# A change to a kernel

A Trainium2 kernel in raw Bass. Each change is traced through the code before it is run; then its result is given, and at the end why.

## The inputs

From the reference program:

~~~python
D_MODEL = 1024
BATCH = 1
SEQ = 256
DEPTH = 2
GRID_W = 64
CTX_LEN = 256
EPS = 1e-6
ROPE_BASE = 10000.0
QBLK = 128
HEAD_DIM = 64
SWA_HEADS = 4
SWA_KV_HEADS = 2
WINDOW = 128
DIFF_HEADS = 4
DIFF_QK_DIM = 32
DIFF_V_DIM = 64
MLA_HEADS = 4
MLA_Q_RANK = 192
MLA_KV_RANK = 128
MLA_NOPE = 64
MLA_ROPE = 32
MLA_V = 64
GDN_HEADS = 4
GDN_DK = 64
GDN_DV = 64
GDN_CONV = 5
GDN_CHUNK = 64
GDN_QKV = 2 * GDN_HEADS * GDN_DK + GDN_HEADS * GDN_DV
N_EXPERTS = 64
N_GROUPS = 8
TOPK_GROUPS = 4
TOP_K = 6
EXPERT_FF = 256
SHARED_FF = 256
ROUTED_SCALE = 2.5
MOE_BLOCK = 128
IN_SPLITS = (
    SWA_HEADS * HEAD_DIM,
    SWA_KV_HEADS * HEAD_DIM,
    SWA_KV_HEADS * HEAD_DIM,
    DIFF_HEADS * 2 * DIFF_QK_DIM,
    DIFF_HEADS * 2 * DIFF_QK_DIM,
    DIFF_HEADS * DIFF_V_DIM,
    MLA_Q_RANK,
    MLA_KV_RANK,
    MLA_ROPE,
    GDN_QKV,
    GDN_HEADS * GDN_DV,
    GDN_HEADS,
    GDN_HEADS,
    GDN_HEADS,
    GDN_HEADS,
)
IN_WIDTH = sum(IN_SPLITS)
~~~

The reference program's inputs, by name, type and shape:

~~~text
x: float32 [1, 256, 1024]
c: float32 [1, 1024]
ctx: float32 [1, 256, 1024]
c_ctx: float32 [1024]
w_ada: float32 [2, 1024, 6144]
b_ada: float32 [2, 6144]
norm1_g: float32 [2, 1024]
norm2_g: float32 [2, 1024]
w_in: float32 [2, 1024, 2672]
w_out: float32 [2, 1024, 1024]
swa_sinks: float32 [2, 4]
diff_lq1: float32 [2, 32]
diff_lk1: float32 [2, 32]
diff_lq2: float32 [2, 32]
diff_lk2: float32 [2, 32]
diff_norm_g: float32 [2, 64]
mla_q_norm_g: float32 [2, 192]
mla_kv_norm_g: float32 [2, 128]
mla_w_uq: float32 [2, 192, 384]
mla_w_ukv: float32 [2, 128, 512]
gdn_conv_w: float32 [2, 5, 768]
gdn_a_log_f: float32 [2, 4]
gdn_a_log_b: float32 [2, 4]
gdn_dt_bias_f: float32 [2, 4]
gdn_dt_bias_b: float32 [2, 4]
gdn_norm_g: float32 [2, 64]
moe_w_router: float32 [2, 1024, 64]
moe_bias: float32 [2, 64]
moe_w_gate: float32 [2, 64, 1024, 256]
moe_w_up: float32 [2, 64, 1024, 256]
moe_w_down: float32 [2, 64, 256, 1024]
shared_w_gate: float32 [2, 1024, 256]
shared_w_up: float32 [2, 1024, 256]
shared_w_down: float32 [2, 256, 1024]
final_norm_g: float32 [1024]
~~~

## The kernel

This version passes the check below. Parts that the changes do not touch are left out, as marked.

~~~python
from contextlib import ExitStack
import math
import numpy as np
import concourse.bass as bass
from concourse import mybir
from concourse.alu_op_type import AluOpType as ALU
ACT = mybir.ActivationFunctionType
AX = mybir.AxisListType
F32 = mybir.dt.float32
I32 = mybir.dt.int32
P = 128
D, KD = 1024, 1024 // P
SEQ = 256
T, NT, NLAT = 512, 4, 2
DEPTH = 2
# ... lines 16 to 20 left out
SLOT = KD * 768
# ... lines 22 to 102 left out
class Steps:
# ... lines 104 to 113 left out
    def done(self, engine, step, layer, *at, by=1):
        name = self.name(engine, step, layer)
        self.count[name] = self.count.get(name, 0) + by
        key = (engine, step, layer, *at)
        assert key not in self.seen, key
        self.seen[key] = self.count[name]
        return self.sem(name), by
    def after(self, engine, step, layer, *at):
        name = self.name(engine, step, layer)
        value = self.known[(engine, step, layer, *at)] if self.known else 1
        return self.sem(name), value
LATE = [(0, j, h) for j in range(3, 8) for h in range(2)] + [(1, j, h) for j in range(8) for h in range(2)]
def ring_chunks():
    late = [(l, 'half', 2 * j + h, 4 + k % 2) for k, (l, j, h) in enumerate(LATE)]
    first = ([(0, 'ada', j, j) for j in range(3)] + [(0, 'in', 3, 0), (0, 'in', 0, 1)] + late[:8] + [(0, 'in', 1, 0)]
             + late[8:16] + [(0, 'in', 2, 1)] + late[16:24] + [(0, 'mla', 0, 0)] + late[24:]
             + [(0, 'out', 0, 1), (0, 'out', 1, 0), (0, 'router', 0, 2), (0, 'shared', 0, 1)])
    second = [(1, 'in', 3, 0), (1, 'in', 0, 1), (1, 'in', 1, 2), (1, 'in', 2, 0), (1, 'mla', 0, 1), (1, 'out', 0, 0), (1, 'out', 1, 1),
              (1, 'router', 0, 2), (1, 'shared', 0, 0)]
# ... lines 133 to 141 left out
def build(nc, io, out, known):
    with ExitStack() as ctx:
        st = Steps(nc, ctx, known)
        done, after = st.done, st.after
        def sb(name, n, parts=P, dt=F32):
# ... lines 147 to 152 stand in the diff
        h_t = sb('h_t', KD * T)
        rows = [sb(f'rows{l}', P) for l in range(DEPTH)]
        cols = [sb(f'cols{l}', 118) for l in range(DEPTH)]
        BCW = 192 + 128 + 64 + 64 + 4 + 64 + 128 + 16
        bc = [sb(f'bc{l}', BCW) for l in range(DEPTH)]
        mod = [sb(f'mod{l}', 96) for l in range(DEPTH)]
        amp = [sb(f'amp{l}', 32) for l in range(DEPTH)]
        small = sb('small', 128)
        cond = sb('cond', KD * 32)
        flags = sb('flags', DEPTH, dt=I32)
        ARENA = 21296
        arena = sb('arena', ARENA)
        bank = [ctx.enter_context(nc.psum_tensor(f'bank{b}', [P, 512], F32)) for b in range(8)]
        def C(name):
            return cst[:, CO[name][0]:CO[name][1]]
        def area(at, *dims, parts=P, dt=None):
            n = int(np.prod(dims))
            assert at + n <= ARENA, (at, n)
            v = arena[0:parts, at:at + n]
            if dt is not None:
                v = v.bitcast(dt)
            if len(dims) == 2:
                v = v.rearrange("p (a b) -> p a b", b=dims[1])
            if len(dims) == 3:
                v = v.rearrange("p (a b c) -> p a b c", b=dims[1], c=dims[2])
            return v, at + n
        ident, ones = C('ident'), C('ones')
# ... lines 180 to 187 left out
        DZ, at = area(0, NT, 272)
        GP, at_gdn = area(at, 6, 520)
        x_rows, _ = area(at_gdn, NT, D)
        AV, at = area(at_gdn, NT, 128)
        BV, at = area(at, NT, 256)
        QMT, at_pa = area(at, 4, T, parts=96)
        CC, _ = area(at, NT, 352)
        rstd_s, n_at = area(at, T)
        rstd_t, n_at = area(n_at, T)
        PA, at_pb = area(at_pa, NT, 384)
        QM, _ = area(at_pa, NT, 384)
        PX3, _ = area(at_pa, 3, 512)
        PB, at_qa = area(at_pb, NT, 512)
        KMT, _ = area(at_pb, 4, T, parts=96)
        DD, _ = area(at_pb, NT, 8, 64)
# ... lines 203 to 209 stand in the diff
        DSQ = ring[:, KD * 512:KD * 512 + NT * 4 * 64].rearrange("p (i n) -> p i n", n=64)
        DKT, at = area(at, 2, T)
        CV, _ = area(at, 6, T)
        PX = [PX3[:, q] for q in range(3)] + [area(at + 512, 512)[0]] + [ring[:, 2 * SLOT + 2048 + 512 * q:2 * SLOT + 2560 + 512 * q] for q in range(4)]
        CQT, at = area(at, 2, T, parts=96)
        CKT, at = area(at, T)
        KV, at = area(at, NT, 512)
# ... lines 217 to 222 stand in the diff
        RINV, at = area(at, NT, 16)
        ESINK, at = area(at, NT, 4)
        SST, at = area(at, NT, 4)
        GT, _ = area(NT * 272, NT, 768)
        at = at_gdn + 6 * T
        GQ, at = area(at, NT, 512, parts=64)
        GK, at = area(at, NT, 512, parts=64)
        at_w = at + 8 * NT * 8
        GA, at = area(ARENA - 256, NT, 8)
        GG, at = area(at, NT, 8)
        GB, at = area(at, NT, 8)
        GC, at = area(at, NT, 8)
        GN, at = area(at, NT, 8)
        GW, _ = area(at, NT * 8)
        GD, at = area(at, NT, 8)
        EG, at = area(at, NT, 8)
        EKD, at = area(at, NT, 8)
        BEG = GA
        QSQ = ring[:, 2 * SLOT:2 * SLOT + NT * 8 * 64].rearrange("p (i n) -> p i n", n=64)
        GSQ, _ = area(at_w, NT * 4, 64)
# ... lines 243 to 253 left out
        YT, _ = area(at_gdn, KD, T)
        WK, at = area(0, NT, 6)
        WS, at = area(at, NT)
        VT, at = (arena[0:NE, at:at + T], at + T)
        LST, at = (arena[0:NE, at:at + T], at + T)
        LEFT, at = area(at, 1)
        COLS = NE * (T // CAP + 1)
        KEYS, at = area(at, NE, parts=NE)
        PERM, at = area(at, NE, parts=NE)
        RANKC, at = area(at, 8, parts=NE)
        MASK, at = area(at, NT, NE)
        EID, at = area(at, NE, parts=1, dt=I32)
        CODI, at = (arena[:, at:at + COLS].bitcast(I32), at + COLS)
        TOKI, at = (arena[:, at:at + COLS].bitcast(I32), at + COLS)
        cix, at = (arena[:, at:at + 3].bitcast(I32), at + 3)
        tix, at = (arena[:, at:at + 3].bitcast(I32), at + 3)
        at_sh = at
        HR, _ = area(at_sh, NT, D)
        xg, at = area(at, 3, D)
        SH1, _ = area(at + 2 * T, 2, T)
        SH2, _ = area(at + 4 * T, 2, T)
        xgT, at = area(at, 2, D)
        sg, at = area(at, 2, FF)
        hh, at = area(at, 2, FF)
        hhT, at = area(at, 2, FF)
        extra_at, fifth_at = ARENA - SLOT, ARENA - 2 * SLOT
        assert at <= fifth_at, (at, fifth_at)
        rstd2_s, at = area(fifth_at, T)
        rstd2_t, at = area(at, T)
        LG, at = area(at, NT, 64)
        CH, at = area(at, NT, 64)
        TOP8, at = area(at, NT * 8, 8)
        GSC, at = area(at, NT, 8)
        GT8, at = area(at, NT, 8)
        GIX, at = area(at, NT, 8, dt=I32)
        GIF, at = area(at, NT, 8)
        GMK, at = area(at, NT, 8)
        OHG, at = area(at, NT * 4, 8)
        E8, at = area(at, NT, 8)
        EIX, at = area(at, NT, 8, dt=I32)
        EIF, at = area(at, NT, 8)
        OH, at = area(at, NT * 6, 64)
        OH2, at = area(at, NT * 6, 64)
        VC, at = area(at, NT, 64)
        SCORES, at = area(at, T)
        SHIFT, at = area(at, 2)
# ... lines 300 to 303 left out
        rows_at, at = area(at_sh, 12, D)
# ... lines 305 to 311 left out
        def chunk(l, kind, j=0):
            return slot(SLOT_OF[l, kind, j])
        def loaded(l, kind, j=0):
# ... lines 315 to 341 left out
        PIECES = [(0, 0, 384, [(PA, 0, 0, 256), (PA, 256, 256, 128)]),
# ... lines 343 to 391 left out
        def _(sp):
            def load_chunk(l, kind, j):
# ... lines 394 to 413 left out
                if kind == 'in':
                    src = io['w_in'][l].rearrange("(k p) n -> p k n", p=P)
# ... lines 416 to 439 left out
                                     'router': ('rt.logits', l, tiles(l) - 1), 'shared': ('sh.down', l, 7)}[kind])
            def load_expert(l, e, n, gu_sem, dn_sem):
# ... lines 442 to 444 left out
                sp.dma_start(gu[:, 0], w[0].rearrange("(p k) n -> p k n", k=KD)).then_inc(gu_sem, 16)
                sp.dma_start(gu[:, 1], w[1].rearrange("(p k) n -> p k n", k=KD)).then_inc(gu_sem, 16)
                sp.dma_start(dn, w[2].rearrange("(p k) n -> p k n", k=2)).then_inc(dn_sem, 16)
            def load_unit(l, u):
                unit, n0 = moe_units(l)[u], loads_of(l)[u]
                rows = [io[k][l] for k in ('moe_w_gate', 'moe_w_up', 'moe_w_down')]
                at_e = []
                for m, r in enumerate(unit):
# ... lines 453 to 455 left out
                    else:
                        e = sp.value_load(EID[0:1, r:r + 1], min_val=0, max_val=NE - 1)
                        at_e.append([w[bass.ds(e, 1)].rearrange("o a b -> (o a) b") for w in rows])
                    gu, _ = expert_views(expert_slot(l, n))
                    if n >= SLOTS:
                        sp.wait_ge(m_sem(l, 'up_done'), unit_of(l, n - SLOTS) + 1)
                    elif n == 4:
                        sp.wait_ge(*after('DVE', 'rt.wts', l))
                    elif n > 0:
                        sp.wait_ge(*freed(l, *EXPERT_AFTER[n]))
                    else:
                        sp.wait_ge(*after('DVE', 'gdn.end', l))
                    for g in range(2):
                        sp.dma_start(gu[:, g], at_e[m][g].rearrange("(p k) n -> p k n", k=KD)).then_inc(st.sem(f'gu{n % SLOTS}_loaded'), 16)
                for m, r in enumerate(unit):
                    n = n0 + m
                    _, dn = expert_views(expert_slot(l, n))
# ... lines 473 to 478 stand in the diff
                             ).then_inc(*done('DMA', 'x.rows', 0, s, by=16))
            load_rows(sp, 0)
            for j in range(3):
# ... lines 482 to 487 stand in the diff
                    load_unit(l, u)
                n_units, rounds = len(moe_units(l)), len(more_starts(l))
                sp.wait_ge(*after('DVE', 'rt.flag', l))
                with sp.If(sp.value_load(flags[0:1, l:l + 1], min_val=0, max_val=NE * CODES) > 0):
                    with sp.Fori(0, NE) as e:
                        sp.wait_ge(m_sem(l, 'down_done'), rounds * e + n_units)
                        load_expert(l, e, 0, m_sem(l, 'more_loaded'), m_sem(l, 'more_loaded'))
                    sp.wait_ge(m_sem(l, 'down_done'), NE * rounds + n_units)
# ... lines 496 to 540 left out
        def scan_bank(l, s, d, name):
            return 4 * d + scan_order(l, d).index((s, name)) % 4
# ... lines 543 to 577 left out
        TR = ([(lambda i, h=h: PA[:, i, P * h:P * h + P], QAT[:, h], P, 64 ** -0.5)
# ... lines 579 to 584 left out
        TM = ([(lambda i, h=h: QM[:, i, 96 * h:96 * h + 96], QMT[:, h], 96, 96 ** -0.5) for h in range(4)]
# ... lines 586 to 622 left out
        def _(pe):
            def mm(o, a, b, first=True, last=True):
                return pe.matmul(o, a, b, start=first, stop=last)
            def tr(o, a):
                return pe.transpose(o, a, ident[0:a.shape[0], 0:a.shape[0]])
            def wait(*step):
                pe.wait_ge(*after(*step))
            def stay_busy(b, n):
                for _ in range(n):
                    mm(bank[b][:], ident, cst[:, 0:512])
# ... lines 633 to 637 left out
            def modulate(j, b):
# ... lines 639 to 644 left out
                last.then_inc(*done('PE', 'mod.chunk', 0, j))
            def turn_modulation(j):
                wait('DVE', 'mod.rows', 0, j)
                for m in range(6):
                    q = 2 * (6 * j + m)
                    last = mm(bank[7][:, q:q + 2], RW[:, j % 2, P * m:P * m + P], C('fold'))
                last.then_inc(*done('PE', 'mod.turn', 0, j))
            def modulate_half(k):
                lw, j, h = LATE[k]
                pe.wait_ge(*loaded(lw, 'half', 2 * j + h))
                if k >= 1:
                    wait('ACT', 'mod.rows', *LATE[k - 1])
                w = kview(chunk(lw, 'half', 2 * j + h), 384)
                for q in range(KD):
# ... lines 659 to 671 stand in the diff
            wait('DMA', 'x.rows', 0, 1)
            for c in range(KD):
                if c == 7:
                    wait('DVE', 'start.cols', 0, 0)
# ... lines 676 to 678 left out
            for l in range(DEPTH):
# ... lines 680 to 684 left out
                if l == 0:
                    for j in range(3):
                        if j >= 2:
                            wait('DVE', 'mod.rows', 0, j - 2)
# ... lines 689 to 704 left out
                for u in range(UNITS):
                    if u >= 4:
                        wait(evac_engine(u), 'proj.out', l, u - 4)
                    if u < 6:
# ... lines 709 to 712 left out
                        for k in range(KD):
                            if u == 0:
                                wait('ACT', 'norm1.bias', l, k)
                            last = mm(bank[u % 4][:, 0:n], w[:, k, P * u:P * u + P], hT[:, k, 0:n], k == 0, k == KD - 1)
                        last.then_inc(*done('PE', 'proj.dqkv', l, u))
                    else:
                        pi, i = divmod(u - 6, NT)
                        j, a, _, _ = PIECES[pi]
# ... lines 721 to 726 left out
                                last = mm(bank[u % 4][:, x:y], hT[:, k, P * i:P * i + P], w[:, k, a + x:a + y], k == 0, k == KD - 1)
# ... lines 728 to 739 stand in the diff
                    if k == 0:
                        wait('DVE', 'rope.a.sum', l)
# ... lines 742 to 748 stand in the diff
                    if 4 <= k < 8:
                        u = (24, 25, 22, 23)[k - 4]
                        wait(evac_engine(u), 'proj.out', l, u)
                    if k == 7:
                        stay_busy(3, 4 if l == 0 else 6)
# ... lines 754 to 758 left out
                    for i in range(NT):
                        last = tr(bank[(k + 4) % 8][0:r, P * i:P * i + P], src(i))
# ... lines 761 to 793 left out
                for step in range(pairs + 3):
                    for u in (2 * step, 2 * step + 1):
                        if u < 2 * pairs:
                            q, k, _ = attention_map(*unit(u))
# ... lines 798 to 800 left out
                    for u in turned(step - 2):
                        if 0 <= u < 2 * pairs:
# ... lines 803 to 807 left out
                            if t >= 2:
                                wait(turned_by(t - 2), 'att.pt', l, t - 2)
# ... lines 810 to 815 stand in the diff
                            t = turn_no(u)
                            wait(turned_by(t), 'att.pt', l, t)
# ... lines 818 to 821 left out
                            for n, kt in enumerate(kts):
                                last = mm(o, PXT[:, t % 4, P * n:P * n + P], attention_map(i, m)[2](kt), n == 0, n == len(kts) - 1)
                            last.then_inc(*done('PE', 'att.pv', l, t))
                stay_busy(0, 2)
                wait('DVE', 'att.y', l, tiles(l) - 1, 1)
                wait('DVE', 'gate.g', l)
                for d in range(2):
                    mm(bank[0][:, 0:32].rearrange("p (i n) -> p i n", n=8)[:, :, 4 * d:4 * d + 4], C('le' if d == 0 else 'ge'),
# ... lines 830 to 842 left out
                for s, name in PE_SCAN:
# ... lines 844 to 848 left out
                    for d in range(2):
# ... lines 850 to 859 left out
                        for h in range(4):
                            for c in range(2):
# ... lines 862 to 882 left out
                                elif name in ('sn0', 'sn1'):
# ... lines 884 to 889 left out
                                else:
                                    x, y = {'kk': (k, k), 'qk': (q, k), 'b2': ('bt', 'b'), 'b2t': ('b', 'bt'),
                                            'z1': ('b2', 'z'), 'b4': ('b2t', 'b2'), 'b4t': ('b2', 'b2t'), 'z2': ('b4', 'z'),
                                            'b8': ('b4t', 'b4'), 'z3': ('b8', 'z'), 'm': ('z', 'n'), 'mt': ('n', 'z'),
                                            'm2t': ('m', 'mt')}[name]
                                    x, y = (v if not isinstance(v, str) else w[v][a, b] for v in (x, y))
                                    last = mm(o[a, b], x, y)
                        last.then_inc(*done('PE', 'scan.' + name, l, s, d))
                stay_busy(scan_bank(l, 3, 0, 'sn0'), 9 if l == 0 else 7)
                wait('DVE', 'gdn.end', l)
                wait('DVE', 'dif.gain', l)
                for c in range(KD):
                    if c >= 4:
# ... lines 903 to 918 left out
                pe.wait_ge(*loaded(l, 'router'))
                w = kview(chunk(l, 'router')[:, 0:KD * NE], NE)
                for k in range(KD):
                    wait('ACT', 'norm2.amp', l, k)
                    strip = slice(64 * (k % 2), 64 * (k % 2) + 64)
                    last = mm(bank[4][strip, 0:n_tok], w[:, k, :], hT[:, k, 0:n_tok], k < 2, k >= KD - 2)
                last.then_inc(*done('PE', 'rt.products', l))
                for k in range(KD):
                    strip = slice(64 * (k % 2), 64 * (k % 2) + 64)
# ... lines 928 to 933 left out
                last.then_inc(*done('PE', 'rt.logits', l, tiles(l) - 1))
# ... lines 935 to 937 left out
                def shared_up(f, g, k0=0, k1=KD):
                    for k in range(k0, k1):
                        if f == g == 0:
                            wait('ACT', 'norm2.bias', l, k)
# ... lines 942 to 1065 left out
                with pe.If(pe.value_load(flags[0:1, l:l + 1], min_val=0, max_val=NE * CODES) > 0):
# ... lines 1067 to 1070 left out
                    with pe.Fori(0, NE) as e:
                        for k in range(more):
# ... lines 1073 to 1077 left out
                            gu, _ = expert_views(expert_slot(l, 0))
# ... lines 1079 to 1092 left out
                for i in range(tiles(l)):
# ... lines 1094 to 1101 left out
                    last.then_inc(*done('PE', 'comb.turn', l, i))
# ... lines 1103 to 1106 left out
                wait('DVE', 'comb.x', l, tiles(l) - 1, KD - 1)
            stay_busy(4, 7)
            wait('DVE', 'fin.scale', 0, KD - 1)
            for i in range(NLAT):
                for half in range(2):
                    for c in range(4):
                        last = tr(bank[2 * i + half][:, P * c:P * c + P], hT[:, 4 * half + c, P * i:P * i + P])
                    last.then_inc(*done('PE', 'fin.turn', 0, i, half))
        @block.vector
        def _(dve):
            def wait(*step):
                dve.wait_ge(*after(*step))
# ... lines 1119 to 1122 left out
            def tt(o, a, b, op=ALU.mult):
                return dve.tensor_tensor(o, a, b, op)
            def stt(o, a, s, b, op0=ALU.mult, op1=ALU.mult):
                return dve.scalar_tensor_tensor(out=o, in0=a, scalar=s, in1=b, op0=op0, op1=op1)
            def bcast(v, *shape):
                return v.unsqueeze(len(v.shape)).broadcast_to(tuple(shape))
# ... lines 1129 to 1140 left out
            def inverse_root(l, norm, n):
                wait('ACT', norm + '.root', l)
                dve.reciprocal(v_rt[:, 0:n], v_rs[:, 0:n]).then_inc(*done('DVE', norm + '.rstd', l))
# ... lines 1144 to 1151 stand in the diff
                stt(am[:, n], md[:, 8 + 24 * n:16 + 24 * n], 1.0, bcast(cols[lw][:, 48 + 8 * n:56 + 8 * n], P, KD, 2), ALU.add, ALU.mult
                    ).then_inc(*done('DVE', 'mod.gain', lw, n))
            wait('PE', 'start.cols', 0)
            dve.tensor_copy(cols[0][:], bank[0][:, 0:118]).then_inc(*done('DVE', 'start.cols', 0, 0))
            for c in range(1, KD, 2):
                wait('PE', 'start.x', 0, c)
                dve.tensor_copy(xT[:, c], bank[(c + 1) % 8][:]).then_inc(*done('DVE', 'start.x', 0, c))
            for l in range(DEPTH):
                n_tok = P * tiles(l)
                streams = range(2) if not latent(l) else range(1)
                md = mod[l][:].rearrange("p (m g) -> p m g", g=2)
                am = amp[l][:].rearrange("p (n c g) -> p n c g", n=2, g=2)
                b = bc[l]
                if l == 0:
                    for j in range(3):
                        wait('PE', 'mod.chunk', 0, j)
                        if j >= 2:
                            wait('PE', 'mod.turn', 0, j - 2)
                        for half in range(2):
                            last = dve.tensor_copy(RW[:, j % 2, 384 * half:384 * half + 384], bank[2 + 2 * (j % 2) + half][:, 0:384])
                        last.then_inc(*done('DVE', 'mod.rows', 0, j))
# ... lines 1173 to 1175 left out
                if l == 0:
                    wait('PE', 'mod.turn', 0, 2)
                    add_bias(0, 0, 0, 18)
                    gain(0, 0)
                wait('DVE', 'mod.gain', l, 0)
                def scaled(lw, c, g):
                    q = slice(SEQ * g, SEQ * g + SEQ)
                    stt(hT[:, c, q], xT[:, c, q], mod_views(lw)[1][:, 0, c, g:g + 1], rstd_t[:, q]).then_inc(*done('DVE', 'norm1.scale', lw, c, g))
                def scaled_half(lw, g):
                    q = slice(SEQ * g, SEQ * g + SEQ)
                    wait('ACT', 'norm1.root', lw, g)
                    dve.reciprocal(rstd_t[:, q], rstd_s[:, q]).then_inc(*done('DVE', 'norm1.rstd', lw, g))
                    wait('DVE', 'norm1.rstd', lw, g)
# ... lines 1189 to 1198 left out
                def convolve(n):
                    tap, c = divmod(n, 6)
                    src = GP[:, c].rearrange("p (g n) -> p g n", g=2)[:, :, tap:tap + 256]
# ... lines 1202 to 1210 left out
                for u in range(1, UNITS, 2):
# ... lines 1212 to 1225 left out
                    if u == 15:
                        wait('ACT', 'proj.out', l, 6)
                        wait('DVE', 'proj.out', l, 7)
                        rope(l, 'rope.a', PA[:, 0:2, :].rearrange("p i (h n) -> p i h n", n=64), 6, 64, C('cos_a'), C('sin_a'),
                             tA[:, 0:768], tB[:, 0:768])
                    if u == 17:
# ... lines 1232 to 1234 left out
                        rope(l, 'rope.b', PB[:, 0:2, :].rearrange("p i (h n) -> p i h n", n=32), 16, 32, C('cos_b'), C('sin_b'),
# ... lines 1236 to 1239 left out
                        dve.tensor_copy(GT[:, n // 2, 512:768], bank[7][:, 0:256]).then_inc(*done('DVE', 'gt.out', l, n))
                if l == 0:
# ... lines 1242 to 1252 stand in the diff
                wait('ACT', 'proj.out', l, 22)
                wait('DVE', 'proj.out', l, 23)
                rope(l, 'rope.k', CC[:, 0:2, 320:352].rearrange("p i (h n) -> p i h n", n=32), 1, 32, C('cos_b'), C('sin_b'),
                     tA[:, 0:64], tB[:, 0:64])
                wait('DVE', 'lat.rstd', l)
                for i in range(NT):
                    for q, (a_, n_) in enumerate(((0, 192), (192, 128))):
# ... lines 1260 to 1262 left out
                for k in range(1, len(TR), 2):
                    _, dst, r, f = TR[k]
# ... lines 1265 to 1276 left out
                for k in range(1, len(TM), 2):
                    _, dst, r, f = TM[k]
# ... lines 1279 to 1283 left out
                wait('DMA', 'bc.all', l, 'gdn_dt_bias_b')
# ... lines 1285 to 1291 left out
                for step in range(pairs + 4):
                    for u in (2 * step, 2 * step + 1):
# ... lines 1294 to 1298 left out
                        src = bank[u % 4][:, 0:n_keys]
                        if m >= 4:
                            dve.tensor_reduce(NEGM[:, i, m:m + 1], src, AX.X, ALU.max, negate=True).then_inc(*done('DVE', 'att.max', l, u))
# ... lines 1302 to 1309 left out
                                dve.tensor_reduce(RINV[:, i, m:m + 1], src, AX.X, ALU.max).then_inc(*done('DVE', 'att.rowmax', l, u))
# ... lines 1311 to 1319 left out
                            dve.tensor_copy(PXT[:, t % 4, 0:n], bank[4 + t % 2][:, 0:n]).then_inc(*done('DVE', 'att.pt', l, t))
# ... lines 1321 to 1334 left out
                        tt(GA, ga, per_tile(b[:, 652:660]), ALU.add).then_inc(*done('DVE', 'gate.a', l))
                        wait('DVE', 'gate.a', l)
                        dve.tensor_scalar(GN, GA, -1.0, None, ALU.mult).then_inc(*done('DVE', 'gate.n', l))
                        wait('DVE', 'gate.n', l)
                        tt(GN, GN, GA, ALU.min).then_inc(*done('DVE', 'gate.min', l))
                    if step == 3:
                        wait('ACT', 'gate.beta', l)
                        dve.tensor_scalar(GB, GB, 1.0, None, ALU.add).then_inc(*done('DVE', 'gate.b1', l))
# ... lines 1343 to 1348 left out
                        stt(GG, GA, -1.0, per_tile(NEXP)).then_inc(*done('DVE', 'gate.g', l))
                        wait('DVE', 'gate.beta', l)
                        dve.tensor_scalar(GN, GB, -1.0, None, ALU.mult).then_inc(*done('DVE', 'gate.nb', l))
# ... lines 1352 to 1357 stand in the diff
                        dve.tensor_reduce(GW[:, a], QSQ[:, a, :], AX.X, ALU.add).then_inc(*done('DVE', 'qk.ss', l, step - 8))
                    if step == 11:
# ... lines 1360 to 1363 left out
                        dve.tensor_scalar(gw3[:, :, 0:4], gw3[:, :, 0:4], 64 ** -0.5, None, ALU.mult).then_inc(*done('DVE', 'qk.qscale', l))
# ... lines 1365 to 1382 left out
                    if at_step == 3 and i >= 0:
                        wait('PE', 'att.pv', l, turn_no(16 * i + 14))
                        tt(Y[:, i, 256:512].rearrange("p (h n) -> p h n", n=64), o_bank(8)[:, 0:256].rearrange("p (h n) -> p h n", n=64),
                           bcast(RINV[:, i, 8:16:2], P, 4, 64)).then_inc(*done('DVE', 'att.y', l, i, 1))
# ... lines 1387 to 1390 left out
                    dve.tensor_reduce(GNS[:, 0:4 * nt], DSQ[:, 0:4 * nt, :], AX.X, ALU.add).then_inc(*done('DVE', 'dif.ss', l))
# ... lines 1392 to 1401 left out
                dve.tensor_copy(GC, bank[0][:, 0:32].rearrange("p (i n) -> p i n", n=8)).then_inc(*done('DVE', 'gc.out', l))
# ... lines 1403 to 1410 left out
                    dve.tensor_copy(GK[:, n // 2, :], bank[turn_bank(n)][0:64, :]).then_inc(*done('DVE', 'gq.out', l, n))
                heads = lambda v: v.rearrange("p (h n) -> p h n", h=4)
                for s, name in DVE_SCAN:
# ... lines 1414 to 1417 left out
                    for d in range(2):
# ... lines 1419 to 1455 left out
                        elif name in ('z', 'imt'):
                            src = 'bt' if name == 'z' else 'mt'
# ... lines 1458 to 1486 left out
                        elif name in ('sdec0', 'sdec1'):
# ... lines 1488 to 1496 left out
                            last = tt(heads(w['stmp']), heads(state(w, 2 * s + n)), bcast(EGL[half_of(n, d)][:, i, 4 * d:4 * d + 4], *over))
                        elif name in ('s0', 's1'):
                            n = int(name[-1])
                            wait('PE', 'scan.sn' + name[-1], l, s, d)
                            if (s, n) == (0, 0):
                                last = dve.tensor_copy(state(w, 1), o('sn0')[:, 0:256])
                            else:
                                wait('DVE', 'scan.sdec' + name[-1], l, s, d)
                                last = tt(state(w, 2 * s + n + 1), o('sn' + name[-1])[:, 0:256], w['stmp'], ALU.add)
                        last.then_inc(*done(*step))
                yg = Y[:, 0:nt, 768:1024].rearrange("p i (h n) -> p i h n", n=64)
                wait('ACT', 'gout.sq', l)
                dve.tensor_reduce(GNS[:, 0:4 * nt], GSQ[:, 0:4 * nt, :], AX.X, ALU.add).then_inc(*done('DVE', 'gout.ss', l))
                wait('ACT', 'gout.root', l)
# ... lines 1511 to 1515 left out
                tt(yg, yg, b[:, 384:448].unsqueeze(1).unsqueeze(1).broadcast_to((P, nt, 4, 64))).then_inc(*done('DVE', 'gout.gain', l))
                wait('DVE', 'gout.gain', l)
# ... lines 1518 to 1521 left out
                    dve.tensor_copy(YT[:, c, 0:n_tok], bank[c % 4][:, 0:n_tok]).then_inc(*done('DVE', 'yt.out', l, c))
# ... lines 1523 to 1533 left out
                dve.tensor_copy(SHIFT, bank[5][:, 0:2]).then_inc(*done('DVE', 'rt.scaled', l))
# ... lines 1535 to 1572 left out
                dve.tensor_copy(GIF[:, 0:nt], GIX[:, 0:nt]).then_inc(*done('DVE', 'rt.gfloat', l))
# ... lines 1574 to 1583 left out
                dve.tensor_scalar(GMK[:, 0:nt], GMK[:, 0:nt], -1.0, 1e30, ALU.add, ALU.mult).then_inc(*done('DVE', 'rt.gbig', l))
# ... lines 1585 to 1596 left out
                dve.tensor_copy(EIF[:, 0:nt], EIX[:, 0:nt]).then_inc(*done('DVE', 'rt.efloat', l))
# ... lines 1598 to 1609 left out
                dve.tensor_scalar(MASK[:, 0:nt], VC[:, 0:nt], 0.0, None, ALU.is_gt).then_inc(*done('DVE', 'rt.mask', l))
# ... lines 1611 to 1614 left out
                dve.tensor_copy(RANKC[:, 1:2], bank[0][0:NE, NE:NE + 1]).then_inc(*done('DVE', 'rt.keys', l))
                wait('DVE', 'rt.keys', l)
                dve.tensor_scalar(KEYS, KEYS, RANKC[:, 0:1], None, ALU.is_gt).then_inc(*done('DVE', 'rt.above', l))
                wait('DVE', 'rt.above', l)
                dve.tensor_reduce(RANKC[:, 2:3], KEYS, AX.X, ALU.add).then_inc(*done('DVE', 'rt.rank', l))
# ... lines 1620 to 1626 left out
                dve.tensor_scalar(LEFT[0:NE], RANKC[:, 4:5], 0.0, None, ALU.max).then_inc(*done('DVE', 'rt.left', l))
# ... lines 1628 to 1734 left out
        def _(act):
            def wait(*step):
                act.wait_ge(*after(*step))
# ... lines 1738 to 1752 left out
            def half_root(l, g):
                wait('PE', 'norm1.sum', l, 2 * g + 1)
                q = slice(SEQ * g, SEQ * g + SEQ)
                func(rstd_s[:, q], bank[2][:, q], ACT.Sqrt, bias=eps, scale=1.0 / D).then_inc(*done('ACT', 'norm1.root', l, g))
            wait('DVE', 'start.cols', 0, 0)
            wait('Pool', 'start.cond', 0)
            func(SC[:, :, 0:2], cols[0][:, 72:88].rearrange("p (g k) -> p k g", g=2), ACT.Silu).then_inc(*done('ACT', 'start.sc', 0))
# ... lines 1760 to 1762 left out
            for l in range(DEPTH):
                n_tok, nt = P * tiles(l), tiles(l)
                streams = range(2) if not latent(l) else range(1)
                md = mod[l][:].rearrange("p (m g) -> p m g", g=2)
# ... lines 1767 to 1774 left out
                for n in range(2 * KD):
# ... lines 1776 to 1779 left out
                    if g == 1:
                        last.then_inc(*done('ACT', 'norm1.bias', l, c))
                wait('Pool', 'pad.zero', l)
                wait('DVE', 'norm1.scale', l, KD - 1, 1)
                for u in range(UNITS):
# ... lines 1785 to 1794 left out
                                            bank[u % 4][:, 0:SEQ * g].rearrange("p (g n) -> p g n", g=g))
                        last.then_inc(*done('ACT', 'proj.out', l, u))
# ... lines 1797 to 1806 stand in the diff
                            func(CV[:, c], CV[:, c], ACT.Silu).then_inc(*done('ACT', 'conv.silu', l, c))
                    if u >= 18 and u % 2 == 0:
# ... lines 1809 to 1813 left out
                for i in range(NT):
                    for q, (a_, n_) in enumerate(((0, 192), (192, 128))):
# ... lines 1816 to 1819 left out
                func(SST[:, :, 2], SST[:, :, 0], ACT.Sqrt, bias=eps, scale=1.0 / 192)
                func(SST[:, :, 3], SST[:, :, 1], ACT.Sqrt, bias=eps, scale=1.0 / 128).then_inc(*done('ACT', 'lat.root', l))
                for k in range(0, len(TR), 2):
                    _, dst, r, f = TR[k]
# ... lines 1824 to 1832 left out
                for k in range(0, len(TM), 2):
                    _, dst, r, f = TM[k]
# ... lines 1835 to 1840 left out
                for step in range(pairs + 2):
# ... lines 1842 to 1848 left out
                    for u in (2 * step, 2 * step + 1):
# ... lines 1850 to 1858 left out
                        src = PX[u % 8] if m < 4 and i < NLAT else bank[u % 4][:, 0:n]
# ... lines 1860 to 2007 left out
            wait('DVE', 'comb.x', DEPTH - 1, NLAT - 1, KD - 1)
            wait('PE', 'fin.sum', 0, 1)
            func(rstd2_s[:, 0:SEQ], bank[2][:, 0:SEQ], ACT.Sqrt, bias=eps, scale=1.0 / D).then_inc(*done('ACT', 'fin.root', 0))
            for i in range(NLAT):
                wait('PE', 'fin.turn', 0, i, 1)
                copy_out(HR[:, i, 512:1024], bank[2 * i + 1][:]).then_inc(*done('ACT', 'fin.rows', 0, i, 1))
                wait('ACT', 'fin.rows', 0, i, 1)
                wait('DVE', 'fin.rows', 0, i, 0)
                act.dma_start(out[0, P * i:P * i + P, :], HR[:, i, :]).then_inc(*done('DMA', 'result.out', 0, i, by=16))
            wait('DMA', 'result.out', 0, NLAT - 1)
        @block.gpsimd
        def _(pool):
            def wait(*step):
                pool.wait_ge(*after(*step))
            def tt(o, a, b, op=ALU.mult):
                return pool.tensor_tensor(o, a, b, op)
            def load_vectors(l):
                q = 0
                for name in ('mla_q_norm_g', 'mla_kv_norm_g', 'diff_norm_g', 'gdn_norm_g', 'swa_sinks', 'moe_bias',
                             'diff_lq1', 'diff_lq2', 'diff_lk1', 'diff_lk2',
                             'gdn_a_log_f', 'gdn_a_log_b', 'gdn_dt_bias_f', 'gdn_dt_bias_b'):
                    src = io[name][l:l + 1, :]
                    n = src.shape[1]
                    pool.dma_start(bc[l][:, q:q + n], io[name][l].partition_broadcast(P)
                                 ).then_inc(*done('DMA', 'bc.all', l, name, by=16))
# ... lines 2033 to 2040 left out
            for l in range(DEPTH):
# ... lines 2042 to 2044 left out
                    pool.memset(GP, 0.0).then_inc(*done('Pool', 'pad.zero', l))
# ... lines 2046 to 2051 stand in the diff
                                 ).then_inc(*done('Pool', 'kf.rope', l))
                wait('DVE', 'qk.qscale', l)
# ... lines 2054 to 2171 left out
def program(nc, arrays, known):
    io = {n: nc.dram_tensor('in_' + n, a.shape, F32, kind="ExternalInput").ap() for n, a in arrays.items()}
# ... lines 2174 to 2185 left out
~~~

## The check

Each version is built for the chip and then run in the instruction-level simulator with its race detector on. The run must end, and the outputs must be finite and agree with the reference within bounds. A version can fail by a data race, a semaphore race, a deadlock, NaN or inf, wrong values, a read of memory that it has not written, or a refusal by the build. The simulator fills memory that was never written with NaN and refuses most reads of bytes that still belong to an earlier tile.

## Change 1, to the kernel above

~~~diff
--- before.py
+++ after.py
@@ -147,6 +147,7 @@
             return ctx.enter_context(nc.sbuf_tensor(name, [parts, n], dt))
         h2_rows = nc.dram_tensor('h2_rows', (T, D), F32).ap()
         y_rows = nc.dram_tensor('y_rows', (CODES, D), F32).ap()
+        mod_rows = nc.dram_tensor('mod_rows', (DEPTH * P, 6 * D), F32).ap()
         cst = sb('cst', NC)
         ring = sb('ring', RING * SLOT)
         x_t = sb('x_t', KD * T)
@@ -203,7 +204,6 @@
         QAT, at = area(at_qa, 2, T)
         KAT, at = area(at, T)
         RW, _ = area(at + T, 2, 768)
-        RWH, _ = area(at + T, 4, 384)
         DQT, at = area(at, 2, T)
         tA, t_at = area(at_qa, 1024)
         tB, t_at = area(t_at, 1024)
@@ -217,6 +217,11 @@
         at_kf = at
         KF, at = area(at_kf, NT * 4, 96)
         PXT, _ = area(at_kf, 4, 512)
+        RWH, _ = area(at_kf, 4, 384)
+        MOD_FROM = (18, 0)
+        MOD_COLS = (352, 256)
+        MODR = [ring[0:2 * (48 - m0), SLOT + 4096 + 512 * q:SLOT + 4608 + 512 * q].rearrange("p (s n) -> p s n", n=P)
+                for q, m0 in enumerate(MOD_FROM)]
         SM, at = area(at, 512)
         NEGM, at = area(at, NT, 16)
         SUMS, at = area(at, NT, 16)
@@ -473,6 +478,14 @@
                     if n >= SLOTS:
                         sp.wait_ge(m_sem(l, 'down_done'), unit_of(l, n - SLOTS) + 1)
                     sp.dma_start(dn, at_e[m][2].rearrange("(p k) n -> p k n", k=2)).then_inc(st.sem(f'dn{n % SLOTS}_loaded'), 16)
+            def load_modulation():
+                for k in range(len(LATE) - 4, len(LATE)):
+                    sp.wait_ge(*after('DMA', f'modrow{k % 4}.out', 0, k))
+                for lw in range(DEPTH):
+                    n = 48 - MOD_FROM[lw]
+                    src = mod_rows[P * lw:P * lw + P].rearrange("(s r) (m n) -> r m s n", r=32, n=P)
+                    for g in range(2):
+                        sp.dma_start(MODR[lw][g * n:g * n + n], src[g, MOD_FROM[lw]:48]).then_inc(*done('DMA', 'modturn.rows', 0, lw, g, by=16))
             sp.dma_start(cst[:], io['cst']).then_inc(*done('DMA', 'cst.all', 0, by=16))
             for s, name in enumerate(('x', 'ctx')):
                 sp.dma_start(x_rows[:, 2 * s:2 * s + 2, :], io[name][0].rearrange("(i p) n -> p i n", p=P)
@@ -482,6 +495,8 @@
                 load_chunk(0, 'ada', j)
             for l in range(DEPTH):
                 for lw, kind, j, _ in ring_chunks()[l][3 if l == 0 else 0:]:
+                    if (lw, kind) == (0, 'router'):
+                        load_modulation()
                     load_chunk(lw, kind, j)
                 sp.wait_ge(*after('DVE', 'rt.ids', l))
                 for u in range(len(moe_units(l))):
@@ -659,13 +674,12 @@
                     rows4 = slice(32 * (q % 4), 32 * (q % 4) + 32)
                     last = mm(bank[4][rows4, 0:384], SC[:, q, :], w[:, q, :], q < 4, q >= 4)
                 last.then_inc(*done('PE', 'mod.half', lw, j, h))
-            def turn_half(k):
-                lw, j, h = LATE[k]
-                wait('ACT', 'mod.rows', lw, j, h)
-                for m in range(3):
-                    q = 112 * lw + 2 * (6 * j + 3 * h + m)
-                    last = mm(bank[6][:, q:q + 2], RWH[:, k % 4, P * m:P * m + P], C('fold'))
-                last.then_inc(*done('PE', 'mod.turn', lw, j, h))
+            def turn_late(lw):
+                wait('DMA', 'modturn.rows', 0, DEPTH - 1, 1)
+                n = 2 * (48 - MOD_FROM[lw])
+                for strip in range(4):
+                    last = mm(bank[7][:, MOD_COLS[lw]:MOD_COLS[lw] + n], MODR[lw][:, strip, :], ident[0:n, 0:n], strip == 0, strip == 3)
+                last.then_inc(*done('PE', 'mod.late', lw))
             wait('DMA', 'cst.all', 0)
             wait('DMA', 'rows.all', 0, 88)
             tr(bank[0][:, 0:118], rows[0][0:118, :]).then_inc(*done('PE', 'start.cols', 0))
@@ -728,12 +742,9 @@
                         last.then_inc(*done('PE', 'proj.unit', l, pi, i))
                     if l == 0:
                         modulate_half(u)
-                        if u >= 1:
-                            turn_half(u - 1)
                     if 16 <= u < 24:
                         turn_gdn(u - 16)
                 if l == 0:
-                    turn_half(len(LATE) - 1)
                     wait('DMA', 'rows.all', 1, 88)
                     tr(bank[6][:, 384:502], rows[1][0:118, :]).then_inc(*done('PE', 'start.cols', 1))
                 for k, (src, _, r, _) in enumerate(TR):
@@ -742,7 +753,7 @@
                     if k == 1:
                         wait('ACT', 'gt.out', l, 6)
                     if k == 2 and l == 0:
-                        wait('DVE', 'mod.bias', 1, 1)
+                        wait('DVE', 'start.cols', 0, 1)
                     if k == 3:
                         wait('DVE', 'rope.b.sum', l)
                         wait('DVE', 'gt.out', l, 7)
@@ -810,6 +821,8 @@
                             for n in range(len(key_tiles(u // 16))):
                                 last = tr(bank[4 + t % 2][:, P * n:P * n + P], PX[u % 8][:, P * n:P * n + P])
                             last.then_inc(*done('PE', 'att.pt', l, t))
+                    if l == 0 and step in (10, 11):
+                        turn_late(step - 10)
                     for u in turned(step - 3):
                         if 0 <= u < 2 * pairs:
                             i, m = unit(u)
@@ -1144,8 +1157,12 @@
                 wait('DVE', norm + '.rstd', l)
             def add_bias(lw, part, m0, m1):
                 md = mod_views(lw)[0]
-                tt(md[:, m0:m1], bank[7 if part == 0 else 6][:, 112 * lw + 2 * m0:112 * lw + 2 * m1].rearrange("p (m g) -> p m g", g=2),
-                   bcast(cols[lw][:, m0:m1], P, m1 - m0, 2), ALU.add).then_inc(*done('DVE', 'mod.bias', lw, part))
+                if part == 0:
+                    src = bank[7][:, 2 * m0:2 * m1].rearrange("p (m g) -> p m g", g=2)
+                else:
+                    wait('PE', 'mod.late', lw)
+                    src = bank[7][:, MOD_COLS[lw]:MOD_COLS[lw] + 2 * (m1 - m0)].rearrange("p (g m) -> p m g", g=2)
+                tt(md[:, m0:m1], src, bcast(cols[lw][:, m0:m1], P, m1 - m0, 2), ALU.add).then_inc(*done('DVE', 'mod.bias', lw, part))
                 wait('DVE', 'mod.bias', lw, part)
             def gain(lw, n):
                 md, am = mod_views(lw)
@@ -1242,11 +1259,6 @@
                     wait('PE', 'start.cols', 1)
                     dve.tensor_copy(cols[1][:], bank[6][:, 384:502]).then_inc(*done('DVE', 'start.cols', 0, 1))
                     wait('DVE', 'start.cols', 0, 1)
-                    add_bias(0, 1, 18, 48)
-                    gain(0, 1)
-                    add_bias(1, 1, 0, 48)
-                    gain(1, 0)
-                    gain(1, 1)
                 wait('ACT', 'lat.root', l)
                 dve.reciprocal(SST[:, :, 2:4], SST[:, :, 2:4]).then_inc(*done('DVE', 'lat.rstd', l))
                 wait('DVE', 'rope.b.sum', l)
@@ -1352,6 +1364,13 @@
                         wait('ACT', 'lam.exp', l)
                         stt(lamt[:, 4:5], lamt[:, 3:4], -lam_init, lamt[:, 2:3], ALU.add, ALU.subtract).then_inc(*done('DVE', 'lam.neg', l))
                         dve.tensor_scalar(b[:, 320:384], b[:, 320:384], 1.0 - lam_init, None, ALU.mult).then_inc(*done('DVE', 'lam.gain', l))
+                    if l == 0 and step == 13:
+                        add_bias(0, 1, 18, 48)
+                        gain(0, 1)
+                    if l == 0 and step == 14:
+                        add_bias(1, 1, 0, 48)
+                        gain(1, 0)
+                        gain(1, 1)
                     if step in (8, 9):
                         a = slice(16 * (step - 8), 16 * (step - 8) + 16)
                         wait('ACT', 'qk.sq', l, 2 * (step - 8) + 1)
@@ -1797,10 +1816,12 @@
                     if l == 0:
                         wait('PE', 'mod.half', *LATE[u])
                         if u >= 4:
-                            wait('PE', 'mod.turn', *LATE[u - 4])
-                        else:
-                            wait('PE', 'mod.turn', 0, 2)
+                            wait('DMA', f'modrow{u % 4}.out', 0, u - 4)
                         copy_out(RWH[:, u % 4, :], bank[4][:, 0:384]).then_inc(*done('ACT', 'mod.rows', *LATE[u]))
+                        lw, j, h = LATE[u]
+                        wait('ACT', 'mod.rows', *LATE[u])
+                        act.dma_start(mod_rows[P * lw:P * lw + P, 768 * j + 384 * h:768 * j + 384 * h + 384], RWH[:, u % 4, :]
+                                      ).then_inc(*done('DMA', f'modrow{u % 4}.out', 0, u, by=16))
                     if u == 14:
                         for c in range(6):
                             wait('DVE', 'conv.tap', l, 4, c)
@@ -2046,6 +2067,9 @@
                 for v in range(4, 8):
                     wait(evac_engine(v), 'up.out', l, v)
                 wait('DVE', 'rope.k.sum', l)
+                if l == 0:
+                    for k in range(len(LATE) - 4, len(LATE)):
+                        wait('DMA', f'modrow{k % 4}.out', 0, k)
                 kf = KF.rearrange("p (i h) n -> p i h n", h=4)
                 pool.tensor_copy(KF[:, :, 0:64], KV.rearrange("p i (h n) -> p (i h) n", n=128)[:, :, 0:64]).then_inc(*done('Pool', 'kf.own', l))
                 pool.tensor_copy(kf[:, :, :, 64:96], CC[:, :, 320:352].unsqueeze(2).broadcast_to((P, NT, 4, 32))
~~~

### Trace

Step 1, the hunks.
- New DRAM `mod_rows`, 256 x 6144.
- `RWH` moves from the `RW` bytes to `at_kf`. `MODR` is two views of ring slot 1. `MOD_COLS` is (352, 256).
- SP: `load_modulation()` waits for the last four `modrow` DMAs and sends four DMAs on `modturn.rows`. It is called before the layer 0 router load.
- PE: `turn_half` (bank 6) becomes `turn_late` (bank 7) at attention steps 10 and 11. The k == 2 wait becomes `start.cols`.
- DVE: `add_bias` part 1 reads bank 7, and the late calls move to steps 13 and 14.
- ACT: the `RWH` waits change, with a DMA to `mod_rows` after each copy.
- Pool: waits for the last four `modrow` DMAs before writing `KF`.

Step 2, place of `RWH`. at_gdn = 1088 + 3120 = 4208. AV, BV and QMT give at_pa = 7792, PA gives 9328, and PB gives at_qa = 11376. QAT, KAT, DQT, DKT end at 14960; CQT, CKT, KV end at 18544 = at_kf. `RWH` is 18544..20080, exactly the size of `KF`. `CV` is 14960..18032 and `RW` is 13424..14960, so neither overlaps. That closes the dropped `wait('PE', 'mod.turn', 0, 2)`, which protected `RW` bytes. `SM` starts at 20080.

Step 3, reuse of `RWH`. `LATE` has 10 + 16 = 26 entries. At u = 0..3 no reuse happens. At u = 4 ACT waits for `modrow0.out` of k = 0, value 16. At u = 25 it waits for k = 21, value 96 on `modrow1`. Each semaphore has at most one DMA in flight. Pool then waits for k = 22..25 before `KF`, and `PXT` comes later through the Pool and PE chain. ACT waits for its own `mod.rows` before each DMA. Bank 4 is protected by PE's kept wait on the previous `mod.rows`.

Step 4, DRAM order. SP waits for k = 22..25, the final values 96, 96, 112, 112 for slots 2, 3, 0, 1. These counts include every earlier DMA of that slot, so all 26 have landed. The Trainium skill says the full increment means that the data has landed, and that is what is awaited.

Step 5, layout. `(s r) (m n) -> r m s n` with r = 32 gives, for `src[g, m0:48]`, shapes [30, 4, 128] and [48, 4, 128]. The destinations are 30 or 48 partitions at g * n, shaped [n, 4, 128], so they match. Layer 0 reads columns from 18 * 128 = 2304 = 768 * 3, the first column written; layer 1 reads all 6144. The product with the identity gives out[p, g * n + m] summed over four strips, which is what `fold` did. K is 60 or 96, M is 128. The read `(g m) -> p m g` fits. Values close.

Step 6, ring bytes. SLOT = 6144, so `MODR` is slot 1 columns 4096..5120. The `out` chunk 0 sits in slot 1 and by its size (KD * 512 = 4096) ends where `MODR` begins. SP loaded it after the `in` 2 readers freed the slot. `shared`, also slot 1, is loaded later and must wait for `out` to be consumed, which PE does after `turn_late`. `DSQ` is in slot 0, `QSQ` and the ring `PX` in slot 2. The wait lines inside `load_chunk` are left out. PE waits for the last `modturn.rows`, 64, all four DMAs. No cycle: SP needs only projection and mla work, which precede step 10.

Step 7, PSUM columns. Layer 0 writes bank 7 columns 352..412, layer 1 writes 256..352. These are disjoint. `o_bank(8)[:, 0:256]` is the diff output. The definition of `o_bank` is left out; bank 7 is the likely one, since scores take 0..3 and turns 4, 5. A pv start clears bits and not data, and each group of matmuls is contiguous on PE, so the sums survive.

Step 8, who touches bank 7 around `turn_late`? PE pv of unit u happens at step u // 2 + 3, taking `turned` as the plain pairs. Units 8..14 of tile 0 run at steps 7..10. DVE then does `wait('PE', 'att.pv', l, turn_no(16 * i + 14))` and reads `o_bank(8)[:, 0:256]`. The loop has pairs + 4 steps and the read is at `at_step == 3`, so tile 0 is read at DVE step 11.

Step 9, is `turn_late(1)` ordered against that read? It runs at PE step 11, after pv of unit 14 at step 10. Its only own wait is `modturn.rows`. The preceding PE work in step 11 (scores of 22 and 23, the turns of 18 and 19) needs evacuations from about DVE or ACT steps 9 to 11, which precede the `att.y` line in DVE order. DVE's read waits only for pv 14, earlier than `turn_late(1)`. Neither side waits for the other. PE may write columns 256..352 while DVE reads columns 0..256, the same bank and the same four quadrants. The Trainium skill's PSUM page says such a pair collides whatever the columns, and asks for semaphores per bank and quadrant. `turn_late(0)` at step 10 comes before pv 14, so it is ordered.

Step 10, the reads at steps 13 and 14. `wait('PE', 'mod.late', lw)` orders the data. PE next writes bank 7 at step 15 (unit 24). Its reuse wait could name `att.y` of tile 0, from DVE step 11, which is before both reads. The PT copy of unit 24 may fall before `add_bias(1, 1, 0, 48)`. This second overlap is possible, and the deciding lines are left out.

Step 11, remaining. `start.cols` of layer 1 is copied from bank 6 before k == 2 reuses it. `gain` after `add_bias` keeps its wait. `mod.bias` and `mod.gain` keep their keys, now later but before the gains are used after attention.

Step 12, weighing. Values, DRAM order, ring space and deadlock close. What stays open is bank 7 shared between PE and DVE: first `turn_late(1)` against `att.y` of tile 0, then perhaps the late `add_bias`. The bytes differ, so the outcome depends on the race being judged per bank, and on `o_bank(8)` being bank 7. The forecast is a PSUM bank conflict, with considerable doubt.

Verdict before the run: it fails with a data race (chance of passing: 48 in 100).

### Result

The version failed with a data race.

~~~text
PsumBankConflict: PSUM bank conflict (core 0): Activation READ(bank4) and the earlier PE WRITE(bank4) both use PSUM bank 4, partitions 0-31, and nothing orders them: the earlier instruction is PE instruction #555 and engine Activation is only synchronized with PE instructions through #550.
Prior Instruction I-3424 :  PE Matmult out=[dt.float32@bank4_set+384:[[512, 128], [1, 128]]] in=[dt.float32@cst_set:[[2653, 128], [1, 128]], dt.float32@arena_set+8944:[[21296, 128], [1, 128]]] start_tensor_calc=True stop_tensor_calc=True is_transpose=True tile_size=(128, 128) tile_position=(0, 0)  update:S[PE_turn_0]++1
Current Instruction I-17043 : ACT Activation wait:S[DMA_modrow1_0]>=96 out=[dt.float32@arena_set+18928:[[21296, 128], [1, 384]]] in=[dt.float32@bank4_set:[[512, 128], [1, 384]], 0, 1, 0] func=ActivationFunctionType.Copy  update:S[ACT_mod_1]++1
~~~

## Trying a fix

The reader in the message, with `S[DMA_modrow1_0]>=96`, is ACT's `mod.rows` copy for u = 25. The earlier write starts at column 384 from arena 8944 = 7792 + 3 * 384, so it is `tr` for k = 0, i = 3, into bank 4. `modulate_half(k)` waits only for copy k - 1; copy 25 was covered by the removed `turn_half(len(LATE) - 1)`. PE must wait for that copy before the transposes.

Bank 7, likely `o_bank(8)`, has the same slip. `turn_late(1)` at step 11 may meet `att.y` of tile 0; at step 10 it precedes pv 14, which `att.y` awaits. Unit 24's pv at step 15 likely lacks order after `add_bias(1, 1, 0, 48)`, so PE must await that too.

~~~diff
--- before.py
+++ after.py
@@ -746,4 +746,5 @@
                         turn_gdn(u - 16)
                 if l == 0:
+                    wait('ACT', 'mod.rows', *LATE[-1])
                     wait('DMA', 'rows.all', 1, 88)
                     tr(bank[6][:, 384:502], rows[1][0:118, :]).then_inc(*done('PE', 'start.cols', 1))
@@ -822,6 +823,9 @@
                                 last = tr(bank[4 + t % 2][:, P * n:P * n + P], PX[u % 8][:, P * n:P * n + P])
                             last.then_inc(*done('PE', 'att.pt', l, t))
-                    if l == 0 and step in (10, 11):
-                        turn_late(step - 10)
+                    if l == 0 and step == 10:
+                        for lw in range(DEPTH):
+                            turn_late(lw)
+                    if l == 0 and step == 15:
+                        wait('DVE', 'mod.bias', 1, 1)
                     for u in turned(step - 3):
                         if 0 <= u < 2 * pairs:
~~~

The first wait orders all bank 4 transposes after ACT's last copy, which needs only PE's finished `mod.half`. Both late turns then stand before pv 14, and pv 24 follows both bias reads. The step 15 wait could deadlock only if DVE needed later PE work before its step 14 reads; the printed order speaks against that. The left-out `o_bank` and `load_chunk` waits, and faults hidden so far, keep some doubt, but a pass is likely. Chance of passing: 77 in 100.

The patched version passed the check.

The run confirms the patched version in the simulator; it was not run on a chip. The first wait cures the fault. It stands before the bank 6 transpose, so it also holds back that one, which the fault did not require. The two bank 7 edits rest on the left-out `o_bank` and reuse waits; no run tested them alone, so they may add unneeded order. Wrong in the forecast: "needs only PE's finished `mod.half`"; copy 25 also waits for `modrow1.out` of k = 21.

## Why change 1 failed

The deciding rule is on the Trainium skill's PSUM page: two engines on one bank and quadrant need an order between them, whatever the columns. Before the change, the opening wait of `turn_half` on `mod.rows` supplied it. A chip could be harmed: besides a collision, transposes i = 0 to 2 write columns 0 to 383, exactly those that ACT reads, perhaps before it has read them.

The trace in hindsight. The class was right, reached by another cause than the reported one: step 12 blames bank 7, while the message names bank 4.

Step 3 decided it: "Bank 4 is protected by PE's kept wait on the previous `mod.rows`". That wait covers the copies of k = 0 to 24 and leaves out k = 25. Step 12, "What stays open is bank 7", is false for the same reason. Step 11 checked bank 6 at k == 2 but not bank 4 at k == 0.

Steps 8 to 10 rested on the left-out `o_bank` and `turned`, and step 6 partly on left-out waits. The failing run stopped before the attention steps, and the patched version changed bank 7 order together with the bank 4 wait. So neither run settles whether the bank 7 doubts were real.

To carry over. When a change deletes a call that both waits and computes, list its waits, and for each, on the last loop trip too, find what else orders the accesses that it kept apart. In PSUM these include any accesses of two engines to one bank and quadrant; here they were the last reader of bank 4 and its next writer.
